# A change to a kernel

A Trainium2 kernel in Tile for eight cores. Each change is traced through the code before it is run; then its result is given, and at the end why.

## The inputs

From the reference program:

~~~python
D_MODEL = 1024
BATCH = 1
SEQ = 256
DEPTH = 2
N_MEM = 256
MLSTM_HEADS = 4
MLSTM_HEAD_DIM = D_MODEL // 16
MLSTM_WIDTH = MLSTM_HEADS * MLSTM_HEAD_DIM
MLSTM_CHUNK = 64
MLSTM_CONV = 4
CONF_CHANNELS = D_MODEL // 4
CONF_KERNEL = 31
FOX_HEADS = 8
FOX_HEAD_DIM = D_MODEL // 16
FOX_WIDTH = FOX_HEADS * FOX_HEAD_DIM
FOX_BLOCK = 128
MIX_WIDTH = MLSTM_WIDTH + CONF_CHANNELS + FOX_WIDTH
XATTN_HEADS = 4
XATTN_HEAD_DIM = D_MODEL // 8
XATTN_WIDTH = XATTN_HEADS * XATTN_HEAD_DIM
D_FF = ((8 * D_MODEL // 3) + 255) // 256 * 256
N_EXPERTS = 8
TOP_K = 2
EXPERT_FF = D_FF
N_DENSE_LAYERS = (DEPTH + 1) // 2
N_MOE_LAYERS = DEPTH // 2
EPS = 1e-6
IN_SPLITS = (2 * MLSTM_WIDTH, MLSTM_WIDTH, MLSTM_WIDTH, MLSTM_HEADS, MLSTM_HEADS,
             2 * CONF_CHANNELS, FOX_WIDTH, FOX_WIDTH, FOX_WIDTH, FOX_HEADS)
IN_WIDTH = sum(IN_SPLITS)
IN_SPLIT_IDX = tuple(int(i) for i in np.cumsum(IN_SPLITS)[:-1])
kernel_name = "hybrid_mlstm_conformer_fox_moe_block"
~~~

## The kernel

This version passes the check below. Parts that the changes do not touch are left out, as marked.

~~~python
import concourse.bass as bass
from concourse import mybir
F32 = mybir.dt.float32
BF = mybir.dt.bfloat16
H = mybir.dt.float16
ALU = mybir.AluOpType
ACTF = mybir.ActivationFunctionType
AX = mybir.AxisListType
GROUPS = [list(range(8))]
ALL8 = ("core_a", "core_b", "hbm")
EPS = 1e-6
DEPTH = 5
def input_shard_spec():
    return {
        "ffn_w_gate": (None, None, ALL8),
        "ffn_w_up": (None, None, ALL8),
        "ffn_w_down": (None, ALL8, None),
        "moe_w_gate": (None, ALL8, None, None),
        "moe_w_up": (None, ALL8, None, None),
        "moe_w_down": (None, ALL8, None, None),
        "fox_b_f": (None, ALL8),
        "mlstm_b_f": (None, ("core_a", "core_b")),
        "mlstm_b_i": (None, ("core_a", "core_b")),
        "mlstm_norm_w": (None, ALL8),
        "conf_conv_w": (None, None, ALL8),
        "conf_conv_b": (None, ALL8),
    }
class ConfNorm:
    def __init__(self, kern, c):
        self.kern, self.c = kern, c
    def center(self):
        kern, c = self.kern, self.c
        mu = kern.ps([32, 32])
        for r in range(8):
            kern.mm(mu[:], kern.cmean[:], c[:, r], r == 0, r == 7)
        self.xc = kern.wt([32, 8, 32], F32, "xc")
        kern.nc.vector.tensor_tensor(out=self.xc[:], in0=c[:], in1=mu[:].unsqueeze(1).to_broadcast([32, 8, 32]), op=ALU.subtract)
    def square(self):
        kern = self.kern
        self.sqb = kern.wt([32, 8, 32], BF, "sqb")
        kern.nc.scalar.activation(self.sqb[:], self.xc[:], ACTF.Square)
    def weigh(self, l):
        kern, xc = self.kern, self.xc
        va = self.va = kern.ps([32, 32])
        for r in range(8):
            kern.mm(va[:], kern.cmean[:], self.sqb[:, r], r == 0, r == 7)
        kern.nc.vector.tensor_tensor(out=xc[:], in0=xc[:], in1=kern.ln[:, 0, l].unsqueeze(2).to_broadcast([32, 8, 32]), op=ALU.mult)
    def finish(self, l):
        kern, nc, xc = self.kern, self.kern.nc, self.xc
        rs = kern.wt([32, 32], F32, "lnrs")
        kern.rstd(rs[:], self.va[:])
        nc.vector.tensor_tensor(out=xc[:], in0=xc[:], in1=rs[:].unsqueeze(1).to_broadcast([32, 8, 32]), op=ALU.mult)
        nc.vector.tensor_tensor(out=xc[:], in0=xc[:], in1=kern.ln[:, 1, l].unsqueeze(2).to_broadcast([32, 8, 32]), op=ALU.add)
class Kernel:
    def __init__(self, tc, ins, outs):
        self.tc, self.nc, self.ins, self.out = tc, tc.nc, ins, outs[0]
        self.sw = 0
        self.pieces = []
    def ps(self, shape, dt=F32):
        return self.psum.tile(shape, dt, tag="ps", name="ps")
    TAGS = {"hall": "big0", "send": "big1", "rx": "big0", "hallk": "big1", "rv": "big0", "res": "big1",
            "sw_e0": "eb", "sw_e1": "ec", "sel": "Pf", "selg": "Pm", "sg": "pt", "hsplit": "E", "h32": "fq",
            "xc": "xw", "sqb": "rsq", "lne": "ec", "xP": "Pf", "xPT": "pt", "fin": "hg", "yb": "hg", "yT": "pay", "onesf": "eb", "zb": "ec"}
    def wt(self, shape, dt, name, bufs=None, pool=None):
        kw = {} if bufs is None else {"bufs": bufs}
        return (pool or self.work).tile(shape, dt, tag=self.TAGS.get(name, name), name=name, **kw)
    def mm(self, out, lhsT, rhs, start, stop):
        return self.nc.tensor.matmul(out, lhsT, rhs, start=start, stop=stop)
    def tp(self, out, in_, n):
        ident = self.identh if in_.dtype == H else self.identb
        return self.nc.tensor.transpose(out, in_, ident[0:n, 0:n])
    def warm(self, n):
        for _ in range(n):
            self.mm(self.idle[:], self.zero[:, 0:128], self.zero[:], True, True)
    def after(self, inst, other):
        if other is None:
            return inst
        self.tc.add_manual_dep(
            inst.ins, other.ins.name,
            mybir.DependencyInfo(mybir.DependencyClass.Sync, mybir.DependencyReason.DATA),
            reason="order")
        return inst
    def exchange(self, dst, src, pat, kind, sizes=None, warm=12):
        tc = self.tc
        with tc.collective(replica_groups=GROUPS, shared_outs=[dst], sems=1) as cc:
            (r,) = cc.sems
            inc = cc.remote_dma_broadcast_einops(dst, src, remote_sem=r, sizes=sizes, **{kind: pat})
            cc.wait_inc(r, inc, acquire=[dst])
        self.warm(warm)
    def sigmoid(self, e, x):
        act = self.nc.scalar.activation
        act(e, x, ACTF.Exp, scale=-1.0)
        act(e, e, ACTF.Ln, bias=1.0)
        return act(e, e, ACTF.Exp, scale=-1.0)
    def stream(self, dst, src):
        i = self.nc.sync.dma_start(out=dst, in_=src)
        if len(self.pieces) >= DEPTH:
            self.after(i, self.pieces[-DEPTH])
        self.pieces.append(i)
    def rstd(self, out, x, scale=1.0):
        self.nc.scalar.activation(out, x, ACTF.Ln, scale=scale, bias=self.epsc[0:x.shape[0]])
        self.last_act = self.nc.scalar.activation(out, out, ACTF.Exp, scale=-0.5)
        return self.last_act
    def table(self, name):
        with self.tc.issue_after(self.last_act.ins):
            self.nc.scalar.preload_act_table_set(name)
    def consts(self):
        nc, C = self.nc, self.const
        self.epsc = C.tile([128, 1], F32, name="epsc")
        nc.vector.memset(self.epsc[:], EPS)
        ones = self.const.tile([128, 128], F32, name="onesf")
        nc.vector.memset(ones[:], 1.0)
        self.onef = ones[0:1, 0:1]
        self.zero = C.tile([128, 256], BF, name="zero")
        nc.vector.memset(self.zero[:], 0.0)
        self.idle = self.psum.tile([128, 256], F32, tag="idle", name="idle", bufs=1)
        self.warm(18)
        def ident(nm, dt):
            t = C.tile([128, 128], dt, name=nm)
            setattr(self, nm, t)
            nc.gpsimd.affine_select(out=t[:], in_=ones[:], pattern=[[-1, 128]], base=0,
                                    channel_multiplier=1, compare_op=ALU.is_equal, fill=0.0)
        ident("identh", H)
        ident("identb", BF)
        self.onesb = C.tile([128, 128], BF, name="onesb")
        nc.vector.memset(self.onesb[:], 1.0)
        self.tri = C.tile([128, 256], BF, name="tri")
        nc.vector.memset(self.tri[:], 1.0)
        self.dmean = C.tile([128, 128], BF, name="dmean")
        nc.vector.memset(self.dmean[:], 1.0 / 1024)
        self.cmean = C.tile([32, 32], BF, name="cmean")
        nc.vector.memset(self.cmean[:], 1.0 / 256)
        self.glu = C.tile([128, 288], H, name="glu")
        nc.vector.memset(self.glu[:], 0.0)
        self.xb = C.tile([128, 260], H, name="xb")
        nc.vector.memset(self.xb[:], 0.0)
        self.vv = C.tile([128, 2, 129], H, name="vv")
        nc.vector.memset(self.vv[:, :, 128:129], 1.0)
        self.fqk = C.tile([128, 2, 256], H, name="fqk")
        nc.vector.memset(self.fqk[:], 0.0)
        nc.vector.memset(self.fqk[64:65, 0], 1.0)
        nc.vector.memset(self.fqk[96:97, 0], 1.0)
        def rest():
            nc.gpsimd.affine_select(out=self.tri[:, 0:128], in_=self.onesb[:], pattern=[[1, 128]], base=0,
                                    channel_multiplier=-1, compare_op=ALU.is_ge, fill=0.0)
            self.maskt = C.tile([128, 128], BF, name="maskt")
            nc.gpsimd.affine_select(out=self.maskt[:], in_=self.zero[:, 0:128], pattern=[[1, 128]], base=0,
                                    channel_multiplier=-1, compare_op=ALU.is_ge, fill=1.0e30)
            self.maskb = C.tile([128, 128], BF, name="maskb")
            nc.gpsimd.affine_select(out=self.maskb[:], in_=self.zero[:, 0:128], pattern=[[-1, 128]], base=0,
                                    channel_multiplier=1, compare_op=ALU.is_ge, fill=-1.0e30)
        return rest
    def late_consts(self):
        nc, C = self.nc, self.const
        self.tris = C.tile([128, 128], BF, name="tris")
        nc.gpsimd.tensor_sub(self.tris[:], self.tri[:, 0:128], self.identb[:])
        self.iota = C.tile([128, 128], F32, name="iota")
        nc.gpsimd.iota(self.iota[:], pattern=[[1, 128]], base=0, channel_multiplier=0,
                       allow_small_or_imprecise_dtypes=True)
    def first_params(self, rest):
        nc, C, ins = self.nc, self.const, self.ins
        r0 = self.wt([16, 128], BF, "rows0", pool=self.early)
        nc.scalar.dma_start(out=r0[0:16], in_=ins["norm_mix_w"][:, :].rearrange("l (k p) -> (l k) p", p=128))
        nwm = self.nwm = C.tile([128, 2, 32], BF, name="nwm")
        cb = self.cb = C.tile([1, 2, 32], BF, name="cb")
        nc.scalar.dma_start(out=nwm[:], in_=ins["mlstm_norm_w"][:, :].partition_broadcast(128))
        nc.scalar.dma_start(out=cb[:], in_=ins["conf_conv_b"][:, :].unsqueeze(0))
        r0m = self.wt([8, 128], BF, "rows0m", pool=self.early)
        r1 = self.wt([24, 128], BF, "rows1", pool=self.early)
        nc.vector.memset(r1[:], 0.0)
        q, pid = nc.gpsimd, self.pid_pool
        gb = self.gb = C.tile([128, 3, 2], BF, name="gb")
        mb = self.mb = C.tile([1, 2, 128], BF, name="mb")
        for j in range(2):
            c = bass.ds((pid // 2) * 64 + 256 * j, 64)
            q.dma_start(out=r1[16:24, 64 * j:64 * j + 64], in_=ins["mlstm_conv_w"][:, :, c].rearrange("l t c -> (l t) c"))
        for l in range(2):
            w = ins["conf_conv_w"][l].flatten()
            q.dma_start(out=r1[8 * l:7 + 8 * l], in_=w[0:896].rearrange("(g f) -> g f", f=128))
            q.dma_start(out=r1[7 + 8 * l:8 + 8 * l, 0:96], in_=w[896:992].unsqueeze(0))
        rest()
        for j, n in enumerate(("fox_b_f", "mlstm_b_i", "mlstm_b_f")):
            q.dma_start(out=gb[:, j], in_=ins[n][:, 0].partition_broadcast(128))
        for j in range(2):
            c = bass.ds((pid // 2) * 64 + 256 * j, 64)
            q.dma_start(out=mb[:, :, 64 * j:64 * j + 64], in_=ins["mlstm_conv_b"][:, c].unsqueeze(0))
        q.dma_start(out=r0m[:], in_=ins["norm_mem_w"][bass.ds(pid // 4, 1)].rearrange("o (k p) -> (o k) p", p=128))
        self.md, self.cd, self.nw = {}, {}, {}
        def norms():
            p = self.ps([128, 16], BF)
            self.tp(p[:], r0[0:16], 16)
            c0 = C.tile([128, 16], F32, name="cols0")
            nc.vector.tensor_copy(c0[:, 0:16], p[:])
            for l in range(2):
                self.nw["norm_mix_w", l] = c0[:, 8 * l:8 * l + 8]
        def mem_norm():
            p = self.ps([128, 8], BF)
            self.tp(p[:], r0m[:], 8)
            self.nmem = C.tile([128, 8], F32, name="colsm")
            nc.vector.tensor_copy(self.nmem[:], p[:])
        self.mem_norm_w = mem_norm
        def taps():
            p = self.ps([128, 24], BF)
            self.tp(p[:], r1[:], 24)
            c1 = C.tile([128, 24], F32, name="cols1")
            nc.vector.tensor_copy(c1[:], p[:])
            self.cw = c1[:, 0:16].rearrange("p (l g) -> p l g", l=2)
            self.mc = c1[:, 16:24].rearrange("p (l t) -> p l t", l=2)
            self.id4 = C.tile([128, 32], BF, name="id4")
            with nc.allow_low_precision("one nonzero term"):
                nc.vector.tensor_reduce(out=self.id4[:], in_=self.identb[:].rearrange("p (j c) -> p c j", j=4), axis=AX.X, op=ALU.add)
        return norms, taps
    def more_params(self):
        nc, C, ins = self.nc, self.const, self.ins
        q = nc.gpsimd
        r2 = self.wt([40, 128], BF, "rows2", pool=self.early)
        for r, nm in ((0, "norm_xattn_w"), (16, "norm_ffn_w")):
            q.dma_start(out=r2[r:r + 16], in_=ins[nm][:, :].rearrange("l (k p) -> (l k) p", p=128))
        q.dma_start(out=r2[32:40], in_=ins["norm_final_w"][:].rearrange("(k p) -> k p", p=128))
        r3 = self.wt([32, 32], BF, "rows3", pool=self.early)
        q.dma_start(out=r3[0:16], in_=ins["conf_ln_w"][:, :].rearrange("l (r c) -> (l r) c", c=32))
        q.dma_start(out=r3[16:32], in_=ins["conf_ln_b"][:, :].rearrange("l (r c) -> (l r) c", c=32))
        def finish():
            p = self.ps([128, 40], BF)
            self.tp(p[:], r2[:], 40)
            c2 = C.tile([128, 40], F32, name="cols2")
            nc.vector.tensor_copy(c2[:], p[:])
            for r, nm in ((0, "norm_xattn_w"), (16, "norm_ffn_w")):
                for l in range(2):
                    self.nw[nm, l] = c2[:, r + 8 * l:r + 8 * l + 8]
            self.nw["norm_final_w", 0] = c2[:, 32:40]
            p3 = self.ps([32, 32], BF)
            self.tp(p3[:], r3[:], 32)
            c3 = C.tile([32, 2, 2, 8], F32, name="cols3")
            nc.vector.tensor_copy(c3[:].rearrange("p a b c -> p (a b c)"), p3[:])
            self.ln = c3
        return finish
    def late_params(self):
        nc, C, ins = self.nc, self.const, self.ins
        self.router = C.tile([128, 8, 8], BF, name="router")
        nc.sync.dma_start(out=self.router[:], in_=ins["router_w"][0].rearrange("(k p) e -> p k e", p=128))
    def diag(self, l, eng):
        nc, C = self.nc, self.const
        md = self.md[l] = C.tile([128, 4, 128], BF, name=f"md{l}")
        eng.tensor_tensor(out=md[:], in0=self.identb[:].unsqueeze(1).to_broadcast([128, 4, 128]),
                          in1=self.mc[:, l].unsqueeze(2).to_broadcast([128, 4, 128]), op=ALU.mult)
        cd = self.cd[l] = C.tile([128, 8, 32], BF, name=f"cd{l}")
        nc.gpsimd.tensor_tensor(out=cd[:], in0=self.id4[:].unsqueeze(1).to_broadcast([128, 8, 32]),
                                in1=self.cw[:, l].unsqueeze(2).to_broadcast([128, 8, 32]), op=ALU.mult)
    def mixer_weights(self, l, hook=None):
        nc, T, pid = self.nc, self.trunk, self.pid_sp
        w = self.ins["w_in"]
        d = {n: T.tile([128, 8, c], BF, tag="w" + n, name="w" + n) for n, c in (("A", 128), ("B", 128), ("C", 64), ("D", 169))}
        h = pid // 2
        for n, c0, off, c in (("D", 160, pid + 3080, 1), ("D", 161, None, 8), ("D", 64, h * 64 + 512, 64),
                              ("D", 0, pid * 64 + 2568, 64), ("D", 128, pid * 32 + 768, 32),
                              ("C", 0, pid * 32 + 1032, 32), ("C", 32, pid * 32 + 1288, 32),
                              ("B", 0, h * 64, 64), ("B", 64, h * 64 + 256, 64),
                              ("A", 0, pid * 64 + 1544, 64), ("A", 64, pid * 64 + 2056, 64)):
            if n == "C" and c0 == 0 and hook:
                hook()
            cols = bass.ds(off, c) if off is not None else slice(1024, 1032)
            self.stream(d[n][:, :, c0:c0 + c], w[l, :, cols].rearrange("(k p) c -> p k c", p=128))
        return d
    def load_wout(self, l):
        w = self.trunk.tile([128, 8, 1024], BF, tag="wout", name="wout")
        src = self.ins["w_out"][l]
        for lo, n, base, step in ((0, 32, 256, 2), (32, 32, 0, 2), (64, 64, 512, 1)):
            v = src[base:base + 8 * n, :].rearrange("(r c) d -> c r d", c=n)
            for r in range(0, 8, step):
                self.stream(w[lo:lo + n, r:r + step], v[:, r:r + step])
        return w
    def load_xattn(self, l):
        wq = self.xpool.tile([128, 8, 512], BF, tag="wq", name="wq")
        wo = self.xpool.tile([128, 4, 1024], BF, tag="wo", name="wo")
        q = self.ins["xattn_w_q"][l].rearrange("(k p) c -> p k c", p=128)
        for k in range(8):
            self.stream(wq[:, k], q[:, k])
        o = self.ins["xattn_w_o"][l].rearrange("(k p) c -> p k c", p=128)
        for k in range(4):
            for j in (0, 512):
                self.stream(wo[:, k, j:j + 512], o[:, k, j:j + 512])
        return wq, wo
    def load_x(self):
        nc = self.nc
        self.xin = self.wt([128, 2, 1024], BF, "xin", pool=self.early)
        xv = self.ins["x"][0].rearrange("(t p) d -> p t d", p=128)
        for t in range(2):
            nc.sync.dma_start(out=self.xin[:, t], in_=xv[:, t])
    def token_ss(self, src, on_act):
        nc = self.nc
        ss = self.wt([128, 1], F32, "ss", bufs=4)
        junk = self.wt([128, 1024], BF, f"junk{on_act}", pool=self.early)
        if on_act:
            nc.scalar.activation(junk[:], src, ACTF.Square, accum_out=ss[:])
        else:
            nc.vector.tensor_tensor_reduce(out=junk[:], in0=src, in1=src, scale=1.0, scalar=0.0, op0=ALU.mult, op1=ALU.add, accum_out=ss[:])
        return ss
    def token_rms(self, ss):
        r = self.wt([128, 1], F32, "rs", bufs=4)
        self.rstd(r[:], ss[:], 1.0 / 1024)
        return r
    def norm_all_tokens(self, norms):
        nc = self.nc
        hall = self.wt([128, 8, 256], H, "hallk")
        self.warm(0)
        ss = [self.token_ss(self.xin[:, t], 1 - t) for t in range(2)]
        dg = []
# ... lines 309 to 315 left out
        for t in range(2):
            for kk in range(2):
                p = self.ps([128, 4, 128])
                for j in range(4):
                    k = kk * 4 + j
                    self.mm(p[:, j], self.xin[:, t, k * 128:(k + 1) * 128], dg[t][:], True, True)
                nd = 3 if kk else 2
                k0 = kk * 4
                nc.vector.tensor_tensor(out=hall[:, k0:k0 + nd, t * 128:(t + 1) * 128], in0=p[:, 0:nd],
                                        in1=w[:, k0:k0 + nd].unsqueeze(2).to_broadcast([128, nd, 128]), op=ALU.mult)
                for j in range(nd, 4):
                    nc.scalar.mul(hall[:, k0 + j, t * 128:(t + 1) * 128], p[:, j], w[:, k0 + j:k0 + j + 1])
        return hall
    def residual_init(self):
        nc = self.nc
        xm = self.wt([32, 1024], BF, "xmine", pool=self.early)
        nc.sync.dma_start(out=xm[:], in_=self.ins["x"][0, bass.ds(self.pid_sp * 32, 32), :])
        def finish():
            p = self.ps([128, 8, 32], BF)
            for k in range(8):
                self.tp(p[:, k], xm[:, k * 128:(k + 1) * 128], 32)
            x = self.wt([128, 8, 32], F32, "xT", bufs=2)
            nc.vector.tensor_copy(x[:], p[:])
            return x
        return finish
    def load_mem(self):
        nc = self.nc
        self.mem = self.wt([128, 2, 1024], BF, "mem", pool=self.early)
        nc.sync.dma_start(out=self.mem[:], in_=self.ins["mem"][0].rearrange("(t p) d -> p t d", p=128))
    def load_wkv(self):
        nc = self.nc
        self.wkv = self.wt([128, 8, 256], BF, "wkv", pool=self.early)
        l, h = self.pid_sp // 4, self.pid_sp % 4
        for j in range(2):
            nc.sync.dma_start(out=self.wkv[:, :, 128 * j:128 * j + 128],
                              in_=self.ins["xattn_w_kv"][bass.ds(l, 1), :, bass.ds(h * 128 + 512 * j, 128)]
                              .rearrange("o (k p) c -> p (o k) c", p=128))
    def memory_transpose(self):
        self.mT = self.wt([128, 8, 256], H, "mT", pool=self.early)
        self.mtp = []
        for t in range(2):
            p = self.ps([128, 8, 128], BF)
            for k in range(8):
                self.tp(p[:, k], self.mem[:, t, k * 128:(k + 1) * 128], 128)
            self.mtp.append(p)
    def memory_copy(self):
        nc = self.nc
        for t in range(2):
            for kk in range(2):
                o, i = self.mT[:, 4 * kk:4 * kk + 4, t * 128:(t + 1) * 128], self.mtp[t][:, 4 * kk:4 * kk + 4]
                if t and kk:
                    nc.vector.tensor_copy(o, i)
                else:
                    nc.scalar.copy(o, i)
    def memory_squares(self, c):
        if c == 0:
            self.msq = self.early.tile([128, 8, 256], BF, tag="xin", name="msq")
        k = slice(2 * c, 2 * c + 2)
        self.nc.gpsimd.tensor_tensor(out=self.msq[:, k], in0=self.mT[:, k], in1=self.mT[:, k], op=ALU.mult)
    def memory_weights(self, c):
        if c == 0:
            self.mem_norm_w()
            self.wk = self.early.tile([128, 8, 256], H, tag="mem", name="wk")
        k = slice(2 * c, 2 * c + 2)
        self.nc.gpsimd.tensor_tensor(out=self.wk[:, k], in0=self.wkv[:, k],
                                     in1=self.nmem[:, k].unsqueeze(2).to_broadcast([128, 2, 256]), op=ALU.mult)
    def memory_rstd(self):
        sp = self.ps([128, 2])
        for t in range(2):
            for k in range(8):
                self.mm(sp[:, t:t + 1], self.msq[:, k, t * 128:(t + 1) * 128], self.onesb[:, 0:1], k == 0, k == 7)
        self.mrs = self.wt([128, 2], F32, "mrs")
        self.rstd(self.mrs[:], sp[:], 1.0 / 1024)
    def memory_kv(self, t):
        nc = self.nc
        if t == 0:
            self.kv = self.wt([128, 512], H, "kvsend", pool=self.early)
            self.kt = self.wt([128, 2, 128], H, "ktok", pool=self.early)
        p = self.ps([128, 256])
        for k in range(8):
            self.mm(p[:], self.mT[:, k, t * 128:(t + 1) * 128], self.wk[:, k], k == 0, k == 7)
        rs = self.mrs[:, t:t + 1]
        nc.scalar.mul(self.kt[:, t], p[:, 0:128], rs)
        nc.vector.tensor_scalar(out=self.kv[:, 256 + 128 * t:384 + 128 * t], in0=p[:, 128:256], scalar1=rs, scalar2=None, op0=ALU.mult)
    def memory_kt(self):
        tpp = self.ps([128, 2, 128], H)
        for t in range(2):
            self.tp(tpp[:, t], self.kt[:, t], 128)
        self.nc.scalar.copy(self.kv[:, 0:256], tpp[:].rearrange("p a b -> p (a b)"))
    def gather_kv(self):
        self.kvall = self.const.tile([128, 8, 512], H, name="kvall")
        self.exchange(self.kvall[:], self.kv[:], "R p f -> S p R f", "repeat")
    def vmem(self, l, t, h):
        return self.kvall[:, 4 * l + h, 256 + t * 128:384 + t * 128]
    def mixer(self, l, hall, w, hook):
        nc = self.nc
        act = nc.scalar.activation
        def hr(k):
            return hall[:, k, :]
        def hl(k, t):
            return hall[:, k, t * 128:(t + 1) * 128]
        cat = self.wt([128, 256], H, "cat", bufs=2)
        hcat = self.wt([32, 256], H, "hcat", bufs=2)
        zd = self.ps([128, 2, 169])
        for t in range(2):
            for k in range(8):
                self.mm(zd[:, t], hl(k, t), w["D"][:, k], k == 0, k == 7)
        hook("zD")
        zc = self.ps([64, 256])
        for k in range(8):
            self.mm(zc[:], w["C"][:, k], hr(k), k == 0, k == 7)
        g = self.wt([128, 2, 3], F32, "g")
        gb = self.gb[:, :, l].unsqueeze(1)
        nc.vector.tensor_tensor(out=g[:, :, 1:3], in0=zd[:, :, bass.ds(self.pid_dve // 2 + 161, 2, 4)],
                                in1=gb[:, :, 1:3].to_broadcast([128, 2, 2]), op=ALU.add)
        nc.vector.tensor_tensor(out=g[:, :, 0:1], in0=zd[:, :, 160:161], in1=gb[:, :, 0:1].to_broadcast([128, 2, 1]), op=ALU.add)
        gf = g[:, :, 0:3:2]
        na = self.wt([128, 2, 2], F32, "na")
        nc.vector.scalar_tensor_tensor(out=na[:], in0=gf, scalar=-1.0, in1=gf, op0=ALU.mult, op1=ALU.min)
        act(na[:], na[:], ACTF.Exp)
        act(na[:], na[:], ACTF.Ln, bias=1.0)
        lf = self.wt([128, 2, 2], F32, "lf")
        nc.vector.scalar_tensor_tensor(out=lf[:], in0=gf, scalar=0.0, in1=na[:], op0=ALU.min, op1=ALU.subtract)
        lfs = self.wt([128, 2, 2, 2], BF, "lfs")
        nc.vector.tensor_copy(lfs[:, 0], lf[:])
        nc.vector.tensor_sub(lfs[:, 1], lf[:], lfs[:, 0])
        hook("gates")
        zb = self.ps([128, 256])
        for k in range(8):
            self.mm(zb[:], w["B"][:, k], hr(k), k == 0, k == 7)
        ec = self.wt([32, 256], F32, "ec")
        og = self.wt([128, 2, 32], F32, "og")
        act(ec[:], zc[32:64], ACTF.Exp, scale=-1.0)
        act(og[:], zd[:, :, 128:160], ACTF.Exp, scale=-1.0)
        act(ec[:], ec[:], ACTF.Ln, bias=1.0)
        xb = self.xb
        nc.scalar.copy(xb[:, 4:260], zb[:])
        act(ec[:], ec[:], ACTF.Exp, scale=-1.0)
        vv = self.vv
        nc.scalar.copy(vv[:, :, 0:128], zd[:, :, 0:128])
        bp = self.ps([128, 2])
        for t in range(2):
            seq = [(s, e) for s in range(t + 1) for e in range(2)]
            for i, (s, e) in enumerate(seq):
                self.mm(bp[:, t:t + 1], self.tri[:, 0:128] if s == t else self.onesb[:], lfs[:, e, s, 1:2], i == 0, i == len(seq) - 1)
        a = self.wt([128, 2], F32, "a")
        nc.vector.tensor_sub(a[:], g[:, :, 1], bp[:])
        as_ = self.wt([128, 2, 2], BF, "as_")
        nc.vector.tensor_copy(as_[:, 0], a[:])
        nc.vector.tensor_sub(as_[:, 1], a[:], as_[:, 0])
        za = self.ps([128, 256])
        for k in range(8):
            self.mm(za[:], w["A"][:, k], hr(k), k == 0, k == 7)
        hook("zA")
        ap_ = self.ps([128, 256])
        for t in range(2):
            for e in range(2):
                self.mm(ap_[:, t * 128:(t + 1) * 128], as_[:, e, t:t + 1].to_broadcast([128, 128]), self.identb[:], e == 0, e == 1)
        cb = self.ps([128, 256])
        for j in range(4):
            self.mm(cb[:], self.md[l][:, j], xb[:, 1 + j:257 + j], j == 0, False)
        self.mm(cb[:], self.mb[:, l], self.onesb[0:1, 0:1].to_broadcast([1, 256]), False, True)
        cp = self.ps([128, 256])
        for i, (s, e) in enumerate(((0, 0), (0, 1), (1, 0), (1, 1))):
            self.mm(cp[64:97, 128 * s:256], lfs[:, e, s, 0:1].to_broadcast([128, 33]), self.tri[:, 0:256 - 128 * s], i == 0, i == 3)
        glu = self.glu
        nc.vector.tensor_tensor(out=glu[0:32, 30:286], in0=zc[0:32], in1=ec[:], op=ALU.mult)
        for j in range(1, 4):
            nc.vector.tensor_copy(glu[32 * j:32 * j + 32, 30 - j:286 - j], glu[0:32, 30:286])
        fqk = self.fqk
        nc.scalar.mul(fqk[0:64, 0], za[0:64], 0.125)
        eb = self.wt([128, 256], F32, "eb")
        act(eb[:], cb[:], ACTF.Exp, scale=-1.0)
        nc.scalar.copy(fqk[0:64, 1], za[64:128])
        act(eb[:], eb[:], ACTF.Ln, bias=1.0)
        nc.scalar.mul(fqk[64:97, 1], cp[64:97], -1.0)
        act(eb[:], eb[:], ACTF.Exp, scale=-1.0)
        hc = self.ps([32, 256])
        for gidx in range(8):
            self.mm(hc[:], self.cd[l][:, gidx], glu[:, 4 * gidx:4 * gidx + 256], gidx == 0, False)
        self.mm(hc[:], self.cb[:, l], self.onesb[0:1, 0:1].to_broadcast([1, 256]), False, True)
        M = self.wt([128, 256], F32, "M")
        nc.vector.tensor_tensor_scan(out=M[:], data0=self.zero[:], data1=ap_[:], initial=0.0, op0=ALU.max, op1=ALU.max)
        Mm = self.wt([128, 2, 128], F32, "Mm")
        nc.vector.tensor_tensor(out=Mm[:], in0=M[:].rearrange("p (t s) -> p t s", t=2),
                                in1=self.maskt[:].unsqueeze(1).to_broadcast([128, 2, 128]), op=ALU.add)
        nc.vector.scalar_tensor_tensor(out=fqk[96:97, 1], in0=cp[96:97], scalar=-1.0, in1=fqk[96:97, 1], op0=ALU.mult, op1=ALU.subtract)
        E = self.wt([128, 384], F32, "E")
        act(E[:, 128:256], M[:, 128:256], ACTF.Exp, scale=-1.0, bias=a[:, 0:1])
        act(E[:, 0:128], Mm[:, 0], ACTF.Exp, scale=-1.0, bias=a[:, 0:1])
        act(E[:, 256:384], Mm[:, 1], ACTF.Exp, scale=-1.0, bias=a[:, 1:2])
        nc.scalar.copy(hcat[:], hc[:])
        hcr = self.wt([32, 8, 32], H, "hcr", bufs=2)
        self.exchange(hcr[:], hcat[:], "R p (S t) -> S p R t", "rearrange", warm=0)
        hook("hc")
        self.warm(4)
        mp = self.ps([128, 2])
        for t in range(2):
            self.mm(mp[:, t:t + 1], M[0:1, t * 128:(t + 1) * 128], self.onef[:], True, True)
        qk = self.wt([64, 2, 256], H, "qk")
        for j in range(2):
            nc.vector.tensor_tensor(out=qk[:, j], in0=cb[64 * j:64 * j + 64], in1=eb[64 * j:64 * j + 64], op=ALU.mult)
        L = self.ps([128, 384])
        for c0, t in ((0, 0), (128, 1)):
            n = 128 * (t + 1)
            self.mm(L[:, c0:c0 + n], fqk[0:97, 0, t * 128:(t + 1) * 128], fqk[0:97, 1, 0:n], True, False)
            self.mm(L[:, c0 + n - 128:c0 + n], self.identb[:], self.maskb[:], False, True)
        self.warm(2)
        S = self.ps([128, 384])
        self.mm(S[:, 0:256], qk[:, 1, 0:128], qk[:, 0, :], True, True)
# ... lines 526 to 537 left out
        nc.vector.tensor_add(em[:], em[:], mp[:])
        self.warm(5)
        num = self.ps([128, 2, 65])
        self.mm(num[:, 0], Pm[:, 0:128], vv[:, 0, 64:129], True, True)
# ... lines 542 to 558 left out
        act(sq[:], sq[:], ACTF.Exp, scale=-0.5)
        self.warm(5)
        hook("tail")
        norm = ConfNorm(self, hcr)
        ptp = self.ps([128, 384], H)
        for i in range(3):
            self.tp(ptp[:, i * 128:(i + 1) * 128], Pf[:, i * 128:(i + 1) * 128], 128)
        nc.vector.tensor_tensor(out=og[:], in0=og[:], in1=self.nwm[:, l].unsqueeze(1).to_broadcast([128, 2, 32]), op=ALU.mult)
        norm.center()
        pt = self.wt([128, 384], H, "pt")
# ... lines 569 to 571 left out
        for t in range(2):
            nc.vector.scalar_tensor_tensor(out=hmo[:, t], in0=num[:, t, mine], scalar=sq[:, t:t + 1], in1=og[:, t], op0=ALU.mult, op1=ALU.mult)
        self.warm(4)
        norm.square()
        of = self.ps([128, 256])
# ... lines 577 to 586 left out
        norm.finish(l)
        self.conf_silu(norm.xc, catr, hook)
        return catr
    def conf_silu(self, xc, out, hook):
        nc = self.nc
        e = self.wt([32, 8, 32], F32, "lne")
        act = nc.scalar.activation
        hook("sent")
        act(e[:], xc[:], ACTF.Exp, scale=-1.0)
        hook("sig1")
        act(e[:], e[:], ACTF.Ln, bias=1.0)
        hook("sig2")
        act(e[:], e[:], ACTF.Exp, scale=-1.0)
        nc.vector.tensor_tensor(out=out[0:32], in0=xc[:], in1=e[:], op=ALU.mult)
    def project_out(self, w, nk, rhs, x):
        nc = self.nc
        p = self.ps([128, 8, 32])
        first = None
        for dt in range(8):
            for k in range(nk):
                i = self.mm(p[:, dt], w[:, k, dt * 128:(dt + 1) * 128], rhs[:, k], k == 0, k == nk - 1)
                first = first or i
        y = self.wt([128, 8, 32], F32, "xT", bufs=2)
        nc.vector.tensor_add(y[:], x[:], p[:])
        return y, first
    def rms(self, x, w, out_dt=H, name="h"):
# ... lines 613 to 615 left out
        xw = self.wt([128, 8, 32], F32, "xw")
        nc.vector.tensor_tensor(out=xw[:], in0=x[:], in1=w.unsqueeze(2).to_broadcast([128, 8, 32]), op=ALU.mult)
        p = self.ps([128, 32])
        for k in range(8):
# ... lines 620 to 622 left out
        h = self.wt([128, 8, 32], out_dt, name)
        nc.vector.tensor_tensor(out=h[:], in0=xw[:], in1=r[:].unsqueeze(1).to_broadcast([128, 8, 32]), op=ALU.mult)
        return h
    def cross(self, l, x, wq, wo):
# ... lines 627 to 640 left out
        P = self.wt([128, 256], H, "xP")
# ... lines 642 to 647 left out
        PT = self.wt([128, 2, 128], H, "xPT")
# ... lines 649 to 656 left out
    def fold(self, rv, x):
        nc = self.nc
        p = self.ps([128, 256])
        for r in range(8):
            self.mm(p[:], self.identb[:], rv[:, r], r == 0, r == 7)
        y = self.wt([128, 8, 32], F32, "xT", bufs=2)
        nc.vector.tensor_add(y[:].rearrange("p a b -> p (a b)"), x[:].rearrange("p a b -> p (a b)"), p[:])
        return y
    def swish_mul(self, dst, gate, up, shape):
        nc = self.nc
        self.sw = 1 - self.sw
        e = self.wt(shape, F32, f"sw_e{self.sw}")
        self.last_act = nc.scalar.activation(e[:], gate, ACTF.Silu)
        return nc.vector.tensor_tensor(out=dst, in0=e[:], in1=up, op=ALU.mult)
    def ffn_dense(self, hall, wg, wu, wdn):
# ... lines 672 to 674 left out
        for m in range(3):
            M = 128 if m < 2 else 96
            p = self.ps([128, 2, 256])
            for j, w in enumerate((wg, wu)):
                for k in range(8):
                    i = self.mm(p[0:M, j], w[:, k, m * 128:m * 128 + M], hall[:, k], k == 0, k == 7)
# ... lines 681 to 683 left out
        for dp in range(4):
            p = self.ps([128, 2, 256])
            for j in range(2):
                dt = dp * 2 + j
                for m in range(3):
                    M = 128 if m < 2 else 96
# ... lines 690 to 692 left out
            if dp % 2:
                nc.scalar.copy(o, i)
            else:
                nc.vector.tensor_copy(o, i)
        return send, ev
    def route(self, h32, pay):
# ... lines 699 to 703 left out
        for e in range(2):
            for k in range(8):
                self.mm(lg[:], hh[:, e, k], self.router[:, k], e == 0 and k == 0, e == 1 and k == 7)
        tpp = self.ps([32, 1024], H)
        for k in range(8):
# ... lines 709 to 724 left out
    def moe(self, rx, wgu, wd, rv):
# ... lines 726 to 728 left out
        pid = self.pid_dve
        nc.vector.tensor_tensor(out=gsel[:].unsqueeze(2), in0=gall[:, :, 0, bass.ds(pid, 1)], in1=gall[:, :, 1, bass.ds(pid, 1)], op=ALU.add)
        mk = self.wt([128, 2], BF, "mk")
        nc.vector.tensor_scalar(out=mk[:], in0=gsel[:], scalar1=0.0, scalar2=None, op0=ALU.is_gt)
# ... lines 733 to 735 left out
        self.mm(pp[:, 0:1], self.tris[:], mk[:, 0:1], True, True)
        self.mm(pp[:, 1:2], self.onesb[:], mk[:, 0:1], True, False)
        self.mm(pp[:, 1:2], self.tris[:], mk[:, 1:2], False, True)
        self.mm(pp[:, 2:3], self.onesb[:], mk[:, 0:1], True, False)
        self.mm(pp[:, 2:3], self.onesb[:], mk[:, 1:2], False, True)
        pos = self.wt([128, 3], F32, "pos")
        nc.vector.tensor_copy(pos[:], pp[:])
# ... lines 743 to 746 left out
        C = 128
        def block(c0, add, mm):
            if c0:
                nc.vector.tensor_scalar(out=pos[:], in0=pos[:], scalar1=-float(c0), scalar2=None, op0=ALU.add)
            sel = self.wt([128, 2, C], H, "sel")
            selg = self.wt([128, 2, C], H, "selg")
# ... lines 753 to 781 left out
            def down(dt, m0, m1):
                for m in range(m0, m1):
                    mm(ps[dt // 2][:, dt % 2], wd[m // 11][:, m % 11, dt * 128:(dt + 1) * 128], aT[:, m], m == 0, m == 21)
            for d0 in (0, 4):
# ... lines 786 to 789 left out
                for d in (d0, d0 + 2):
                    down(d + 1, 0, 22)
                    if d == d0:
                        nc.scalar.copy(yT[:, d:d + 2], ps[d // 2][:])
                    else:
                        nc.vector.tensor_copy(yT[:, d:d + 2], ps[d // 2][:])
            yb = self.wt([128, 8, 128], H, "yb", pool=self.late)
            for q in range(4):
# ... lines 798 to 800 left out
                if q % 2:
                    nc.vector.tensor_copy(yb[:, 2 * q:2 * q + 2], yp[:])
                else:
                    nc.scalar.copy(yb[:, 2 * q:2 * q + 2], yp[:])
            for dp in range(4):
# ... lines 806 to 808 left out
                for j in range(2):
# ... lines 810 to 814 left out
                    elif j:
                        nc.scalar.copy(o, i)
                    else:
                        nc.vector.tensor_copy(o, i)
        eng = nc.tensor
# ... lines 820 to 823 left out
        def mm_n(out, lhsT, rhs, start, stop):
            if start:
                return self.mm(out, lhsT, rhs, start, stop)
            return self.mm(out.shape_from_register(reg), lhsT, rhs.shape_from_register(reg), start, stop)
# ... lines 828 to 835 left out
    def run(self):
        tc, nc, ins = self.tc, self.nc, self.ins
        with tc.sbuf_pool(name="const", bufs=1) as self.const, \
                tc.sbuf_pool(name="work", bufs=1) as self.work, \
                tc.sbuf_pool(name="wgu", bufs=1) as wgup, \
                tc.sbuf_pool(name="xattn", bufs=1, side="right") as self.xpool, \
                tc.psum_pool(name="psum", bufs=7) as self.psum:
            wgu = [wgup.tile([128, 2, 8, 256], BF, name=f"wgu{c}") for c in range(11)]
            def load_wgu(cs):
                for c in cs:
                    for j, nm in enumerate(("moe_w_gate", "moe_w_up")):
                        src = ins[nm][0, 0, :, c * 256:(c + 1) * 256].rearrange("(k p) f -> p k f", p=128)
                        for k in range(0, 8, 2):
                            self.stream(wgu[c][:, j, k:k + 2], src[:, k:k + 2])
            with tc.sbuf_pool(name="trunk", bufs=1, side="right") as self.trunk:
                with tc.sbuf_pool(name="early", bufs=1) as self.early:
                    nc.scalar.preload_act_table_set("natural_log_exp_and_others")
                    self.load_x()
                    self.pid_sp = nc.sync.partition_id()
                    self.pid_pool = nc.gpsimd.partition_id()
                    rest = self.consts()
                    norms, taps = self.first_params(rest)
                    finish2 = self.more_params()
                    self.pid_dve = nc.vector.partition_id()
                    state = {}
                    w0 = self.mixer_weights(0, self.load_mem)
                    self.load_wkv()
                    xinit = self.residual_init()
                    wout0 = self.load_wout(0)
                    wq0, wo0 = self.load_xattn(0)
                    self.late_params()
                    load_wgu(range(0, 4))
                    hall = self.norm_all_tokens(norms)
                    self.warm(8)
                    state = {}
                    def hook(i):
                        if i == "zD":
                            self.memory_transpose()
                            taps()
                        elif i == "gates":
                            self.memory_copy()
                            self.diag(0, nc.vector)
                            for c in range(4):
                                self.memory_squares(c)
                        elif i == "hc":
                            for c in range(4):
                                self.memory_weights(c)
                            self.memory_rstd()
                        elif i == "tail":
                            finish2()
                        elif i == "sent":
                            self.memory_kv(0)
                        elif i == "sig1":
                            self.memory_kv(1)
                            state["x"] = xinit()
                        elif i == "sig2":
                            self.memory_kt()
                            self.gather_kv()
                    catr = self.mixer(0, hall, w0, hook)
                    xT = state["x"]
                with tc.sbuf_pool(name="ffn", bufs=1) as fp:
                    fg = fp.tile([128, 8, 352], BF, name="fg")
                    fu = fp.tile([128, 8, 352], BF, name="fu")
                    fd = fp.tile([128, 3, 1024], BF, name="fd")
                    for t, nm in ((fg, "ffn_w_gate"), (fu, "ffn_w_up")):
                        src = ins[nm][0].rearrange("(k p) c -> p k c", p=128)
                        for k in range(0, 8, 2):
                            self.stream(t[:, k:k + 2], src[:, k:k + 2])
                    for m in range(3):
                        n = 128 if m < 2 else 96
                        for j in (0, 512):
                            self.stream(fd[0:n, m, j:j + 512], ins["ffn_w_down"][0, m * 128:m * 128 + n, j:j + 512])
                    w1 = self.mixer_weights(1)
                    wout1 = self.load_wout(1)
                    wq1, wo1 = self.load_xattn(1)
                    load_wgu(range(4, 11))
                    xT, ev = self.project_out(wout0, 8, catr, xT)
                    xT, ev = self.cross(0, xT, wq0, wo0)
                    h = self.rms(xT, self.nw["norm_ffn_w", 0])
                    self.table("silu_and_others")
                    hall = self.wt([128, 8, 8, 32], H, "hall")
                    self.exchange(hall[:], h[:], "R p k t -> S p k R t", "repeat")
                    self.late_consts()
                    self.diag(1, nc.gpsimd)
                    send, ev = self.ffn_dense(hall[:].rearrange("p k r t -> p k (r t)"), fg, fu, fd)
                    self.table("natural_log_exp_and_others")
                    rv = self.wt([128, 8, 256], H, "rv")
# ... lines 923 to 929 left out
            with tc.sbuf_pool(name="wdA", bufs=1) as wdp, \
                    tc.sbuf_pool(name="wdB", bufs=1, side="right") as wdq:
                self.late = wdp
                wd = [wdp.tile([128, 11, 1024], BF, name="wdA"), wdq.tile([128, 11, 1024], BF, name="wdB")]
# ... lines 934 to 943 left out
                rv = self.xpool.tile([128, 8, 256], H, tag="wq", name="rvm")
# ... lines 945 to 958 left out
def kernel(tc, ins, outs):
    E = mybir.EngineType
    with tc.manual_schedule(engines={E.PE, E.Activation, E.DVE, E.Pool}):
        Kernel(tc, ins, outs).run()
~~~

## The check

Each version is built for the chip and then run in the instruction-level simulator with its race detector on. The run must end, and the outputs must be finite and agree with the reference within bounds. A version can fail by a data race, a semaphore race, a deadlock, NaN or inf, wrong values, a read of memory that it has not written, or a refusal by the build. The simulator fills memory that was never written with NaN and refuses most reads of bytes that still belong to an earlier tile. Tile gives a tile its slot at its first write; tiles of one tag take their slots in the order in which the code first writes them, while other ready work may be reordered; a deadlock over slots is found when the kernel is built.

## Change 1, to the kernel above

~~~diff
--- before.py
+++ after.py
@@ -163,8 +163,6 @@
         nc.scalar.dma_start(out=r0[0:16], in_=ins["norm_mix_w"][:, :].rearrange("l (k p) -> (l k) p", p=128))
         nwm = self.nwm = C.tile([128, 2, 32], BF, name="nwm")
         cb = self.cb = C.tile([1, 2, 32], BF, name="cb")
-        nc.scalar.dma_start(out=nwm[:], in_=ins["mlstm_norm_w"][:, :].partition_broadcast(128))
-        nc.scalar.dma_start(out=cb[:], in_=ins["conf_conv_b"][:, :].unsqueeze(0))
         r0m = self.wt([8, 128], BF, "rows0m", pool=self.early)
         r1 = self.wt([24, 128], BF, "rows1", pool=self.early)
         nc.vector.memset(r1[:], 0.0)
@@ -180,10 +178,12 @@
             q.dma_start(out=r1[7 + 8 * l:8 + 8 * l, 0:96], in_=w[896:992].unsqueeze(0))
         rest()
         for j, n in enumerate(("fox_b_f", "mlstm_b_i", "mlstm_b_f")):
-            q.dma_start(out=gb[:, j], in_=ins[n][:, 0].partition_broadcast(128))
+            nc.scalar.dma_start(out=gb[:, j], in_=ins[n][:, 0].partition_broadcast(128))
         for j in range(2):
             c = bass.ds((pid // 2) * 64 + 256 * j, 64)
             q.dma_start(out=mb[:, :, 64 * j:64 * j + 64], in_=ins["mlstm_conv_b"][:, c].unsqueeze(0))
+        q.dma_start(out=cb[:], in_=ins["conf_conv_b"][:, :].unsqueeze(0))
+        q.dma_start(out=nwm[:], in_=ins["mlstm_norm_w"][:, :].partition_broadcast(128))
         q.dma_start(out=r0m[:], in_=ins["norm_mem_w"][bass.ds(pid // 4, 1)].rearrange("o (k p) -> (o k) p", p=128))
         self.md, self.cd, self.nw = {}, {}, {}
         def norms():
@@ -257,7 +257,7 @@
                               ("C", 0, pid * 32 + 1032, 32), ("C", 32, pid * 32 + 1288, 32),
                               ("B", 0, h * 64, 64), ("B", 64, h * 64 + 256, 64),
                               ("A", 0, pid * 64 + 1544, 64), ("A", 64, pid * 64 + 2056, 64)):
-            if n == "C" and c0 == 0 and hook:
+            if n == "B" and c0 == 0 and hook:
                 hook()
             cols = bass.ds(off, c) if off is not None else slice(1024, 1032)
             self.stream(d[n][:, :, c0:c0 + c], w[l, :, cols].rearrange("(k p) c -> p k c", p=128))
@@ -424,6 +424,7 @@
         zc = self.ps([64, 256])
         for k in range(8):
             self.mm(zc[:], w["C"][:, k], hr(k), k == 0, k == 7)
+        hook("zC")
         g = self.wt([128, 2, 3], F32, "g")
         gb = self.gb[:, :, l].unsqueeze(1)
         nc.vector.tensor_tensor(out=g[:, :, 1:3], in0=zd[:, :, bass.ds(self.pid_dve // 2 + 161, 2, 4)],
@@ -441,8 +442,20 @@
         nc.vector.tensor_sub(lfs[:, 1], lf[:], lfs[:, 0])
         hook("gates")
         zb = self.ps([128, 256])
-        for k in range(8):
-            self.mm(zb[:], w["B"][:, k], hr(k), k == 0, k == 7)
+        def project_b():
+            for k in range(8):
+                self.mm(zb[:], w["B"][:, k], hr(k), k == 0, k == 7)
+        if l:
+            project_b()
+        else:
+            self.warm(6)
+        bp = self.ps([128, 2])
+        for t in range(2):
+            seq = [(s, e) for s in range(t + 1) for e in range(2)]
+            for i, (s, e) in enumerate(seq):
+                self.mm(bp[:, t:t + 1], self.tri[:, 0:128] if s == t else self.onesb[:], lfs[:, e, s, 1:2], i == 0, i == len(seq) - 1)
+        if not l:
+            project_b()
         ec = self.wt([32, 256], F32, "ec")
         og = self.wt([128, 2, 32], F32, "og")
         act(ec[:], zc[32:64], ACTF.Exp, scale=-1.0)
@@ -453,19 +466,17 @@
         act(ec[:], ec[:], ACTF.Exp, scale=-1.0)
         vv = self.vv
         nc.scalar.copy(vv[:, :, 0:128], zd[:, :, 0:128])
-        bp = self.ps([128, 2])
-        for t in range(2):
-            seq = [(s, e) for s in range(t + 1) for e in range(2)]
-            for i, (s, e) in enumerate(seq):
-                self.mm(bp[:, t:t + 1], self.tri[:, 0:128] if s == t else self.onesb[:], lfs[:, e, s, 1:2], i == 0, i == len(seq) - 1)
         a = self.wt([128, 2], F32, "a")
         nc.vector.tensor_sub(a[:], g[:, :, 1], bp[:])
         as_ = self.wt([128, 2, 2], BF, "as_")
         nc.vector.tensor_copy(as_[:, 0], a[:])
         nc.vector.tensor_sub(as_[:, 1], a[:], as_[:, 0])
         za = self.ps([128, 256])
-        for k in range(8):
-            self.mm(za[:], w["A"][:, k], hr(k), k == 0, k == 7)
+        def project_a():
+            for k in range(8):
+                self.mm(za[:], w["A"][:, k], hr(k), k == 0, k == 7)
+        if l:
+            project_a()
         hook("zA")
         ap_ = self.ps([128, 256])
         for t in range(2):
@@ -475,6 +486,8 @@
         for j in range(4):
             self.mm(cb[:], self.md[l][:, j], xb[:, 1 + j:257 + j], j == 0, False)
         self.mm(cb[:], self.mb[:, l], self.onesb[0:1, 0:1].to_broadcast([1, 256]), False, True)
+        if not l:
+            project_a()
         cp = self.ps([128, 256])
         for i, (s, e) in enumerate(((0, 0), (0, 1), (1, 0), (1, 1))):
             self.mm(cp[64:97, 128 * s:256], lfs[:, e, s, 0:1].to_broadcast([128, 33]), self.tri[:, 0:256 - 128 * s], i == 0, i == 3)
@@ -869,20 +882,20 @@
                     self.warm(8)
                     state = {}
                     def hook(i):
-                        if i == "zD":
+                        if i == "zC":
+                            taps()
                             self.memory_transpose()
-                            taps()
                         elif i == "gates":
+                            self.diag(0, nc.vector)
                             self.memory_copy()
-                            self.diag(0, nc.vector)
                             for c in range(4):
                                 self.memory_squares(c)
                         elif i == "hc":
                             for c in range(4):
                                 self.memory_weights(c)
-                            self.memory_rstd()
                         elif i == "tail":
                             finish2()
+                            self.memory_rstd()
                         elif i == "sent":
                             self.memory_kv(0)
                         elif i == "sig1":
~~~

### Trace

1. The diff, hunk by hunk.
 - `first_params`, first hunk: the loads of `nwm` and `cb` leave the scalar queue.
 - `first_params`, second hunk: the three `gb` loads move from `q` (Pool) to `nc.scalar`; `cb` and `nwm` now load on `q` before `r0m`.
 - `mixer_weights`: `load_mem` is issued before the first B piece instead of the first C piece.
 - `mixer`: a new `hook("zC")` after `zc`.
 - `mixer`: `zb` is filled through `project_b`. Layer 1 fills it before `bp`; layer 0 runs `warm(6)`, `bp`, then `zb`. The old `bp` block goes.
 - `mixer`: `za` is filled through `project_a`. Layer 1 keeps the old place; layer 0 fills it after `cb`.
 - `run`'s hook: `taps` and then `memory_transpose` move to "zC"; `diag` precedes `memory_copy`; `memory_rstd` moves from "hc" to "tail".

2. Small loads. Is every byte still written before it is read? `gb` is [128,3,2]; j = 0, 1, 2 write both layers each, and the first reader is the `g` add. `cb` is [1,2,32], one load, first read by the last matmul into `hc`. `nwm` is [128,2,32], read by the `og` product after "tail". Each load stays in code ahead of its reader, so the dependency is recorded and Tile waits on the DMA.

3. Are the new queues legal? The Trainium skill's DMA page ties cast and accumulate to GpSimd and transpose to SP/ACT. `gb` on the scalar queue would therefore fail if its source were not bf16. The input dtypes are not printed. `nwm`, a `partition_broadcast` parameter of the same kind, was loaded into a BF tile from the scalar queue by the passing kernel, and `w_in` goes to BF tiles over `sync`. That points to bf16 parameters throughout, though it does not prove the three biases. Plain loads of `cb` and `nwm` on `q` are allowed. Descriptor load is small: 128 partitions times at most two runs per `gb` load, far under the 65,535 limit.

4. `load_mem` later on `sync`. Can its position close a cycle? Through `after`, stream pieces wait for `self.pieces[-DEPTH]`, earlier DMAs on the same stream, and `load_mem` is not entered in `pieces`. For layer 0 the pieces are five D, two C, then `load_mem`, then B and A. The condition `n == "B" and c0 == 0` is met once. Layer 1 passes no hook. `self.mem` is assigned during `mixer_weights(0, ...)`, before `mixer`, so the name exists at "zC". None of these loads waits for a mixer matmul, since the weight tiles are fresh.

5. PSUM slots in layer 0, seven for tag `ps`. By first write: zd(1), zc(2), taps' `p`(3), mtp0(4), mtp1(5), bp(6), zb(7), ap_(8), cb(9), za(10), cp(11), hc(12). `zb` is declared before `bp` but first written after it, and the slot comes at the write.
 - Any leftover tiles from `norm_all_tokens` are released by copies that precede `mixer` on their engines; part of that function is left out.
 - ap_ needs one release: taps' `p` is freed by the `c1` copy, which DVE runs before `g`.
 - cb needs mtp0, freed by two scalar copies in `memory_copy`, which Act runs before `ec`.
 - za needs mtp1, freed by one scalar copy and one DVE copy at "gates".
 - cp needs another: `bp` is freed by the subtraction into `a`, `zb` by the `xb` copy, `zd` by the `vv` copy and the `g` adds.
 - hc takes another of those. At most zc, ap_, cb, za, cp and hc must then live together, six of seven.

6. Could the engines block each other in order? PE: zd, zc, taps transpose, mem transposes, six idle matmuls, `bp`. `bp` waits for `lfs`.
 - DVE reaches `lfs` after the `c1` copy, `id4`, `g`, `na` and `lf`; its inputs include the taps transpose, zd and Act's two `na` activations. All of those come earlier than `bp` on PE.
 - Act then runs `memory_copy`, needing mtp0 and mtp1, which PE wrote before `bp`; then `ec` and `og`, then `xb`, needing zb, which PE writes after `bp`. `bp` does not need `xb`, so that link closes.
 - DVE at "gates": `diag`'s `md` product, the last mem copy, then `a` from `bp`. All inputs come earlier on PE.
 - PE's `ap_` waits for `as_`, which depends only on `bp`, `g` and earlier DVE work. PE's `cb` waits for `xb` and `md`; both are reached.
 - `project_a` follows `cb`. The first reader of `za` is `nc.scalar.mul(fqk[0:64, 0], za[0:64], 0.125)`, further down in code, so it waits for the eight matmuls.

7. Are the new names set in time? `diag(0, ...)` reads `self.mc`, `self.cw` and `self.id4`, all set in `taps()` at "zC"; "gates" comes later. `tri` and `onesb`, read by the earlier `bp`, come from `consts` and `rest()`. The two columns of `bp` are accumulation groups run one after the other in one bank, k counts 2 and 4, with start at i == 0 and stop at the last. The PSUM page says a start clears the bank's bits, not its data; column 0 is finished before column 1 starts, so no partial sum is lost. No unrelated matmul falls inside a `zb` or `za` group.

8. Pool's order. `diag` now puts the `cd` product before the squares. `cd` needs `id4` and `c1`, from DVE. The squares need `mT`, from Act and DVE copies. `msq` takes tag "xin" of the early pool, whose matmul readers finish in `norm_all_tokens`; `wk` takes tag "mem" at "hc", after both mem transposes. Neither tag's order of first writes changes.

9. `memory_rstd` at "tail". Is `mrs` ready for `memory_kv`? "sent" comes after "tail", inside `conf_silu`, so yes. `sp` is a third `ps` tile after `finish2`'s two. `finish2`'s are freed by DVE copies issued at once; `sp` by Act's Ln, whose predecessor on Act is the `sq` Exp. That Exp rests on work before "tail" on PE (lines 542 to 558 are left out). The squares were queued on Pool before `wk`. The live set printed there is `num`, p, p3, sp, ptp and mu, with p, p3 and sp releasing without needing later PE work. Ln and Exp stay in the loaded table set, and `self.last_act` is overwritten by `rms` before `table`.

10. Layer 1. Its PE order is zb, bp, za, as before; `bp` now stands ahead of the `ec` activations in code, but those are on Act. Its hook is in lines 923 to 929, left out; what it does with "zC" is not visible, and `hook` in layer 0 merely ignores unknown names such as "zD" and "zA".

11. Weighing. No printed line gives a race, a cycle or an unwritten read. The riskiest access is `bp` and `zb` written ahead of `ap_` with all seven slots filled; it is closed by the `c1` copy that frees taps' slot before `g`. The remaining doubts are the bias dtype on the scalar queue and the unseen layer 1 hook. The forecast is a pass.

Verdict before the run: it passes the check (chance of passing: 87 in 100).

### Result

The version passed the check.

## Why change 1 passed

A near version read memory that it had not written, or went out of bounds:

~~~text
concourse.bass_interp.WorkerFailure: Worker process crashed during simulation: 1 (exit code 1), 2 (exit code 1), 3 (exit code 1), 4 (exit code 1), 5 (exit code 1), 6 (exit code 1), 7 (exit code 1), 8 (exit code 1)
Worker 1 raised RuntimeError: Attempt to read data for psum tensor ps_452 (id: 12) accessed memory that's potentially conflicting with
- ps_359 (line 60, id: 6)
(The other workers' errors are in this exception's `raised`, and on stderr.)
~~~

From that version to this one:

~~~diff
--- before.py
+++ after.py
@@ -450,4 +450,11 @@
         else:
             self.warm(6)
+        bp = self.ps([128, 2])
+        for t in range(2):
+            seq = [(s, e) for s in range(t + 1) for e in range(2)]
+            for i, (s, e) in enumerate(seq):
+                self.mm(bp[:, t:t + 1], self.tri[:, 0:128] if s == t else self.onesb[:], lfs[:, e, s, 1:2], i == 0, i == len(seq) - 1)
+        if not l:
+            project_b()
         ec = self.wt([32, 256], F32, "ec")
         og = self.wt([128, 2, 32], F32, "og")
@@ -460,11 +467,4 @@
         vv = self.vv
         nc.scalar.copy(vv[:, :, 0:128], zd[:, :, 0:128])
-        bp = self.ps([128, 2])
-        for t in range(2):
-            seq = [(s, e) for s in range(t + 1) for e in range(2)]
-            for i, (s, e) in enumerate(seq):
-                self.mm(bp[:, t:t + 1], self.tri[:, 0:128] if s == t else self.onesb[:], lfs[:, e, s, 1:2], i == 0, i == len(seq) - 1)
-        if not l:
-            project_b()
         a = self.wt([128, 2], F32, "a")
         nc.vector.tensor_sub(a[:], g[:, :, 1], bp[:])
~~~

The change puts `zb`'s eight matmuls into `project_b()`, so `zb` is filled where the call stands. It could most easily have broken at `nc.scalar.copy(xb[:, 4:260], zb[:])`. The check above says that Tile gives a tile its slot at its first write. Tile takes dependencies from a tile's access history, so an access depends only on accesses traced before it.

In layer 0 the order here is `warm(6)`, the `bp` matmuls, `project_b()`, then the copy. Layer 1 calls `project_b()` sooner still. The line that holds is `if not l:` with `project_b()` placed before `ec`.

In the near version both that call and the `bp` block stood after the `vv` copy, so in layer 0 the `xb` copy was traced with no writer of `zb` before it. No matmul could order it, and `zb` owned no slot. The message reports a read of `ps_452` that may conflict with `ps_359`. It names neither variable. The hunks move only the `bp` block and this call, the order of PE's instructions is the same in both versions, and `bp`'s reader stays after its writes, so the read of `zb` in layer 0 is the only read that the repair puts behind its writes.

`za` gets the same treatment safely: in layer 0 `project_a()` follows `cb`'s matmuls and precedes `nc.scalar.mul(fqk[0:64, 0], za[0:64], 0.125)`.

On a chip. No chip run of this version is shown, and a pass in the simulator leaves that open.

The trace in hindsight. The forecast was right. Step 6 decided it with "`xb`, needing zb, which PE writes after `bp`", though it compared engine order and never stated that the call precedes the copy in the code; it did so for `za`. Step 11 named slot pressure as the riskiest access, not this read.

Step 6 also says of the inputs of `lfs` that "All of those come earlier than `bp` on PE", which is false of the two `na` activations: they run on Act, and `bp` waits for them through `lfs`.

One claim of step 8 is false: "`diag` now puts the `cd` product before the squares". `diag` already preceded `memory_squares` before the change; it only moved ahead of `memory_copy`.

The pass settles, for the simulator, the bias loads on the scalar queue and layer 1's hook. Steps 5, 8, 9 and 10 leaned on left-out lines; step 3's bf16 was a guess.

To carry over. When a matmul group is wrapped in a function and its call is moved for one layer only, find every reader of its PSUM tile and check that the call stands before each in code order, for each branch.
